# A change to a kernel

A Trainium2 kernel in Tile. Each change is traced through the code before it is run; then its result is given, and at the end why.

## The inputs

From the reference program:

~~~python
D_MODEL = 1024
BATCH = 1
SEQ = 256
DEPTH = 1
GRID_W = 64
CTX_LEN = 256
W_CONV = 1024
CONV_K = 31
W_LRU = 1024
LRU_HEADS = 8
LRU_HEAD_DIM = W_LRU // LRU_HEADS
LRU_CONV_K = 4
LRU_C = 8.0
N_GROUPS = 4
EXPERTS_PER_GROUP = 4
N_EXPERTS = N_GROUPS * EXPERTS_PER_GROUP
TOP_K_IN_GROUP = 2
D_EXPERT = 512
EPS = 1e-6
SPLITS = (W_CONV, 2 * W_CONV, 2 * W_CONV + W_LRU, 2 * W_CONV + 2 * W_LRU, 2 * W_CONV + 2 * W_LRU + D_MODEL)
REC0 = 2 * W_CONV + W_LRU
REC1 = 2 * W_CONV + 2 * W_LRU
IN_COLS = 2 * W_CONV + 2 * W_LRU + 2 * D_MODEL
kernel_name = "hybrid_conformer_rglru_hmoe_prefix_block"
~~~

The reference program's inputs, by name, type and shape:

~~~text
x: float32 [1, 256, 1024]
c: float32 [1, 1024]
ctx: float32 [1, 256, 1024]
c_ctx: float32 [1024]
w_ada: float32 [1, 1024, 6144]
b_ada: float32 [1, 6144]
g_mix: float32 [1, 1024]
w_in: float32 [1, 1024, 6144]
b_in: float32 [1, 6144]
conv_w: float32 [1, 31, 1024]
conv_b: float32 [1, 1024]
ln_g: float32 [1, 1024]
ln_b: float32 [1, 1024]
w_pa: float32 [1, 1024, 1024]
lru_conv_w: float32 [1, 4, 1024]
lru_conv_b: float32 [1, 1024]
w_r_f: float32 [1, 8, 128, 128]
b_r_f: float32 [1, 8, 128]
w_i_f: float32 [1, 8, 128, 128]
b_i_f: float32 [1, 8, 128]
lam_f: float32 [1, 1024]
w_r_b: float32 [1, 8, 128, 128]
b_r_b: float32 [1, 8, 128]
w_i_b: float32 [1, 8, 128, 128]
b_i_b: float32 [1, 8, 128]
lam_b: float32 [1, 1024]
w_pb: float32 [1, 1024, 1024]
w_o: float32 [1, 1024, 1024]
g_ffn: float32 [1, 1024]
w_grp: float32 [1, 1024, 4]
b_grp: float32 [1, 4]
w_er: float32 [1, 1024, 16]
b_er: float32 [1, 16]
w_gate: float32 [1, 16, 1024, 512]
w_up: float32 [1, 16, 1024, 512]
w_down: float32 [1, 16, 512, 1024]
g_final: float32 [1024]
~~~

## The kernel

This version passes the check below. Parts that the changes do not touch are left out, as marked.

~~~python
from contextlib import ExitStack
import concourse.bass as bass
import concourse.tile as tile
from concourse import mybir
from concourse._compat import with_exitstack
F32 = mybir.dt.float32
F32R = mybir.dt.float32r
BF = mybir.dt.bfloat16
I32 = mybir.dt.int32
AF = mybir.ActivationFunctionType
ALU = mybir.AluOpType
AX = mybir.AxisListType
PSUM = bass.MemoryType.PSUM
D = 1024
N = 256
NEXP = 16
FE = 512
EPS = 1e-6
XR0 = 3072
CAP = 64
STATIC = (8, 9, 10, 11)
NB = 15
NT = 8
# ... lines 24 to 38 stand in the diff
@with_exitstack
def hybrid_block(ctx: ExitStack, tc: tile.TileContext, a, out):
    nc = tc.nc
    in_order = [True]
    def io(ins):
        if in_order[0]:
            tc.keep_in_program_order(ins)
        return ins
    V, P, S, T = nc.vector, nc.gpsimd, nc.scalar, nc.tensor
    dma, dma2, dma3 = nc.sync.dma_start, nc.scalar.dma_start, nc.gpsimd.dma_start
    def keep_order(engines, since=0):
        for e in engines:
            before = None
            for ins in nc.cur_bb.bb.instructions[since:]:
                if ins.engine == e.engine:
                    if before is not None:
                        tc.add_manual_dep(ins, before, mybir.DependencyInfo(mybir.DependencyClass.NoSync,
                                                                            mybir.DependencyReason.DATA),
                                          reason="program order")
                    before = ins.name
    def pool(stack, name, side="left", **kw):
        return stack.enter_context(tc.tile_pool(name=name, bufs=1, side=side, **kw))
    cp = pool(ctx, "const")
    bp = pool(ctx, "big")
    wp = pool(ctx, "weights")
    front = ctx.enter_context(ExitStack())
    fp = pool(front, "front")
    ps = ctx.enter_context(tc.tile_pool(name="ps", bufs=1, space=PSUM))
    def big(shape, dt, name):
        return bp.tile(list(shape), dt, name=name, tag="b8", bufs=NB)
    def half(shape, dt=F32, name="t1"):
        return cp.tile(list(shape), dt, name=name, tag="t1", bufs=NS)
    def tmp(shape, dt=F32, name="t2"):
        return cp.tile(list(shape), dt, name=name, tag="t2", bufs=NT)
    def bank(tag, bufs, shape=(128, 512), dt=F32):
        return ps.tile(list(shape), dt, name=tag, tag=tag, bufs=bufs)
    def accum(i):
        return bank(("acca", "accb")[i % 2], 2)
    def misc(shape=(128, 512), dt=F32):
        return bank("misc", 2, shape, dt)
    def side_bank(shape=(128, 512)):
        return bank("side", 2, shape)
    def raw_tile(shape):
        return wp.tile(list(shape), F32, name="raw", tag="raw", bufs=NR)
    def bcast_rows(ap, n):
        return bass.AP(tensor=ap.tensor, offset=ap.offset, ap=[[0, 128], [1, n]])
# ... lines 85 to 89 left out
    io(dma(cc[:, :, 0], a["c"][0].rearrange("(p k) -> p k", k=8)))
    io(dma2(cc[:, :, 1], a["c_ctx"].rearrange("(p k) -> p k", k=8)))
    xin = big([128, 2, D], F32, "xin")
    xv = a["x"][0].rearrange("(b p) d -> p b d", p=128)
    io(dma(xin, xv))
    wada = a["w_ada"][0].rearrange("(p k) c -> p k c", k=8)
    jp = tmp([128, 128], I32, name="jp")
    io(P.iota(jp, pattern=[[1, 128]], base=0, channel_multiplier=-1))
    slots0 = cp.tile([128, 129], F32, name="slots0")
    io(P.iota(slots0, pattern=[[1, 129]], base=0, channel_multiplier=0,
# ... lines 100 to 102 left out
    io(V.tensor_scalar(ident, jp, 0.0, None, op0=ALU.is_equal))
    utri = cp.tile([128, 128], BF, name="utri")
    io(V.tensor_scalar(utri, jp, 0.0, None, op0=ALU.is_gt))
# ... lines 106 to 111 left out
    io(V.memset(inv, 1.0 / D))
# ... lines 113 to 121 left out
    io(S.activation(th, cc, AF.Tanh, scale=0.5))
    sc = fp.tile([128, 8, 32], F32, name="sc")
    io(V.memset(sc, 0.0))
    io(V.scalar_tensor_tensor(th, th, 1.0, cc, op0=ALU.add, op1=ALU.mult))
    io(V.tensor_scalar(sc[:, :, 0:2], th, 0.5, None, op0=ALU.mult))
    adas = tc.dram_tile([2, 4, 512], F32, name="adas")
    ada_w, ada_sum = {}, {}
    def ada_load(n):
        g, k = n // 8 + 1, n % 8
        ada_w[n] = raw_tile([128, 2048])
        dma(ada_w[n], wada[:, k, 2048 * g:2048 * g + 2048])
    def ada_step(n):
        g, k = n // 8, n % 8
        if k == 0:
            ada_sum[g] = misc()
        for j in range(4):
            T.matmul(ada_sum[g][32 * j:32 * j + 32, :], sc[:, k], ada_w[n][:, 512 * j:512 * j + 512],
                     start=(k == 0), stop=(k == 7))
    def ada_store(g):
        arow = tmp([128, 512], name="arow")
        S.activation(arow, ada_sum[g], AF.Copy)
        dma(adas[g], arow.rearrange("(j r) c -> j r c", r=32)[:, 0, :])
    win = a["w_in"][0]
    win_k = win.rearrange("(k p) c -> p k c", p=128)
    wsc, wraw = {}, {}
    rows = big([128, 2, D], F32, "rows")
    VI, NV, small_loads = {}, 0, []
    brows = tmp([12, 512], name="brows")
    rows3 = rows[0:3, 1]
# ... lines 151 to 157 stand in the diff
                     ("brf", a["b_r_f"].rearrange("l h d -> l (h d)")),
                     ("bif", a["b_i_f"].rearrange("l h d -> l (h d)")),
                     ("brb", a["b_r_b"].rearrange("l h d -> l (h d)")),
                     ("bib", a["b_i_b"].rearrange("l h d -> l (h d)"))):
        n = ap.shape[0]
        VI[name] = NV
        small_loads.append((rows[NV:NV + n, 0], ap))
        NV += n
    def some_small(n):
        for dst, src in small_loads[:n]:
            io(dma(dst, src))
        del small_loads[:n]
    def wload(src):
        raw = raw_tile((128, 4, 512))
        io(dma(raw, src))
        return raw
    for s4, c0 in enumerate((1024, 0, 1024, 0)):
        for i in range(2):
            wsc[s4, i] = big([128, 8, 256], F32, "wsc")
            io(dma(wsc[s4, i], wada[:, :, 1024 * i + 256 * s4:1024 * i + 256 * s4 + 256]))
            some_small(2 + 2 * (s4 > 0))
        wraw[c0, s4 // 2] = wload(win_k[:, 4 * (s4 // 2):4 * (s4 // 2) + 4, c0:c0 + 512])
        some_small(2)
    def wload(src):
        raw = raw_tile((128, 4, 512))
        io(dma(raw, src))
        return raw
    MAGIC = 0x5F3759DF
    def rsqrt(m, shape, alloc, e=V):
        y = alloc(shape, "rsy")
        t = alloc(shape, "rst")
        h = alloc(shape, "rsh")
        io(e.tensor_scalar(y.bitcast(I32), m.bitcast(I32), 1, None, op0=ALU.logical_shift_right))
        io(e.tensor_scalar(y.bitcast(I32), y.bitcast(I32), -1, MAGIC, op0=ALU.mult, op1=ALU.add))
        io(e.tensor_scalar(h, m, -0.5, None, op0=ALU.mult))
        n = shape[1]
        for _ in range(3):
            if n == 2:
                for b in range(n):
                    bs = slice(b, b + 1)
                    io(e.scalar_tensor_tensor(t[:, bs], y[:, bs], h[:, bs], y[:, bs], op0=ALU.mult, op1=ALU.mult))
                for b in range(n):
                    bs = slice(b, b + 1)
# ... lines 201 to 208 left out
        io(V.tensor_scalar(m, ssq, EPS, None, op0=ALU.add))
        return rsqrt(m, [128, 2], lambda s, n: cp.tile(s, F32, name=name + n))
    xnT = [big([128, 4, 512], F32, f"xnT{i}") for i in range(2)]
    def norm_scaled(si, src):
        xn = big([128, 2, D], F32, "xn")
        ssq = cp.tile([128, 2], F32, name=f"ssq{si}")
        for b in range(2):
            io(S.activation(xn[:, b], src[:, b], AF.Square, scale=1.0 / 32.0, accum_out=ssq[:, b:b + 1]))
        rs = row_rstd(ssq, f"rm{si}")
        for b in range(2):
            io(S.activation(xn[:, b], src[:, b], AF.Copy, scale=rs[:, b:b + 1]))
        return xn
    def norm_turned(si, xn):
        for b in range(2):
            for h in range(2):
                pt = bank("side" if si == 0 and b else "misc", 2, (128, 4, 128))
                for q in range(4):
                    t = 4 * h + q
                    io(T.transpose(pt[:, q, :], xn[:, b, 128 * t:128 * t + 128], ident))
                c0 = 256 * si + 128 * b
                io(V.tensor_copy(xnT[h][:, :, c0:c0 + 128], pt))
    xn_x = norm_scaled(1, xin)
    hxh, hxl = [], []
    for i in range(2):
        hxh.append(big([128, 4, 512], F32R, f"hxh{i}"))
        hxl.append(big([128, 4, 512], F32R, f"hxl{i}"))
    v3 = fp.tile([128, 8, 3], F32, name="v3")
    mod = fp.tile([128, 2, 2, 8], F32, name="mod")
    gsc = fp.tile([128, 2, 8], F32, name="gsc")
    def modulate(rr, c0, ts):
        hxs = {}
        for t in ts:
            hxs[t] = tmp([128, 256], name="hxt")
            io(V.tensor_scalar(hxs[t], xnT[t // 4][:, t % 4, c0:c0 + 256], gsc[:, rr, t:t + 1], mod[:, 0, rr, t:t + 1],
                               op0=ALU.mult, op1=ALU.add))
# ... lines 244 to 250 stand in the diff
            for k in range(8):
                r = 64 * (k % 2) + 32 * i
                io(T.matmul(pm[r:r + 32, :], sc[:, k], wsc[s4, i][:, k], start=(k < 2), stop=(k > 5)))
        arow = tmp([128, 256], name="arow")
        io(S.copy(arow, pm))
        return arow
    def modulation(s4, arow):
        pa = side_bank((128, 2, 2, 2))
        ts = slice(2 * s4, 2 * s4 + 2)
        for q in range(2):
            io(T.matmul(pa[:, q].rearrange("p i r -> p (i r)"), arow[:, 128 * q:128 * q + 128], rsel,
                        start=True, stop=True))
        io(V.tensor_tensor(mod[:, :, :, ts], pa.rearrange("p q i r -> p i r q"),
                        v3[:, ts, 1:3].rearrange("p q i -> p i q")[:, :, None].to_broadcast([128, 2, 2, 2]), op=ALU.add))
# ... lines 265 to 279 stand in the diff
    def mms(ops, start, stop, w=1):
        first, final = {}, {}
        n = [(i, pr) for i in range(len(ops)) for pr in ((0, 0), (0, 1) if w == 0 else (1, 0))] + \
            [(i, (1, 0) if w == 0 else (0, 1)) for i in range(len(ops))]
        for j, (i, pr) in enumerate(n):
            first.setdefault(id(ops[i][0]), j)
            final[id(ops[i][0])] = j
        for j, (i, pr) in enumerate(n):
            o, l, r = ops[i]
            ins = io(T.matmul(o, l[pr[0]], r[pr[1]], start=start and first[id(o)] == j,
                              stop=stop and final[id(o)] == j))
        return ins
    last = [None]
    def add_bias(o, i, stop=False):
        io(T.matmul(o, bsel[:, i:i + 1].to_broadcast([44, 128]), bhl, start=True, stop=stop))
    def project(act, w, c0, split=False):
        wv = w.rearrange("(k p) c -> p k c", p=128)
        o = [accum(0), accum(1)]
        for h in range(2):
            w = wsplit(wload(wv[:, 4 * h:4 * h + 4, c0:c0 + 512]))
            for bs in ((0,), (1,)) if split and h else ((0, 1),):
                for q in range(2):
                    last[0] = mms([(o[b], [x(4 * h + k, b) for x in act], w[k])
                                   for k in (2 * q, 2 * q + 1) for b in bs],
                                  start=(h + q == 0), stop=(h + q == 2))
        return o
    hx = [lambda kk, b, x=x: x[kk // 4][:, kk % 4, 256 + 128 * b:384 + 128 * b] for x in (hxh, hxl)]
    def cm(t):
        return lambda kk, b: t[:, kk, 128 * b:128 * b + 128]
    def to_cm(src, alt=False):
        pt = bank("side" if alt else "misc", 2, (128, 4, 128))
# ... lines 311 to 317 stand in the diff
        for b in range(2):
            io(S.activation(ts[b], og[c0][b], AF.Tanh, scale=0.5))
        return ts
    def glu_mul(ts, c0):
        for b in range(2):
# ... lines 323 to 341 stand in the diff
    def glu_product(c0, s4):
        mms([(og[c0][b], [x(2 * s4 + k, b) for x in hx], wglu[c0, s4][k]) for k in range(2) for b in range(2)],
            start=False, stop=(s4 == 3))
    wglu = {}
    cols = (1536, XR0, 512, XR0 + 512, 2048, 2560, 5120, 5632, 4096, 4608)
    wraws, wparts, outs = {}, {}, og
    def fetch(n):
        if n < 2 * len(cols):
            h, c0 = n % 2, cols[n // 2]
            wraws[n] = wload(win_k[:, 4 * h:4 * h + 4, c0:c0 + 512])
    def cast(n, q):
        if n < 2 * len(cols):
            wparts[n, q] = wsplit_half(wraws[n], q)
    def product(n, q):
        h, c0 = n % 2, cols[n // 2]
        turned_ = XR0 <= c0 < XR0 + D
        if h + q == 0:
            outs[c0] = [accum(t) for t in range(4 if turned_ else 2)]
            if not turned_:
                for b in range(2):
                    add_bias(outs[c0][b], c0 // 512)
        o, w = outs[c0], wparts[n, q]
        if turned_:
            last[0] = mms([(o[t], [x[:, 128 * t:128 * t + 128] for x in w[k]],
                            (hxh[h][:, 2 * q + k], hxl[h][:, 2 * q + k])) for k in range(2) for t in range(4)],
# ... lines 367 to 371 left out
    for _ in range(WARM0):
        T.matmul(warm[:, 0:128], ident, ident, start=True, stop=True)
    pms = modulation_sums(0)
    pv = side_bank((128, 8, 3))
    for t in range(8):
        io(T.transpose(pv[:, t], rows3[:, 128 * t:128 * t + 128], ident[0:3, 0:3]))
    io(V.tensor_copy(v3, pv))
    io(V.tensor_copy(bhl[0:12, :], brows))
    io(V.tensor_tensor(bhl[32:44, :], brows, bhl[0:12, :].bitcast(F32), op=ALU.subtract))
# ... lines 381 to 401 left out
    ct = big([128, 2, D], F32, "ct")
    dma(ct, a["ctx"][0].rearrange("(b p) d -> p b d", p=128))
    fetch(1)
    modulation(3, pms)
    pv = side_bank((128, 8, 64))
    for t in range(8):
        T.transpose(pv[:, t, 0:NV], rows[0:NV, 0, 128 * t:128 * t + 128], ident[0:NV, 0:NV])
    vt = fp.tile([128, 8, NV], F32, name="vt")
    S.activation(vt, pv[:, :, 0:NV], AF.Copy)
    def vec(name, t, off=0):
        i = VI[name] + off
        return vt[:, t, i:i + 1]
# ... lines 414 to 416 left out
    def constants():
# ... lines 418 to 420 left out
        yield
        V.scalar_tensor_tensor(ab, mx, 2.0, lam, op0=ALU.mult, op1=ALU.add)
        yield
        V.tensor_scalar(ab, ab, 87.0, None, op0=ALU.min)
        yield
        V.memset(sx, 1.0)
        yield
        V.memset(ng, 0.0)
        yield
        for j in range(6, -1, -1):
            st_ = float(2 ** j)
            V.tensor_scalar(gt, ab, st_ * LN2_HI, None, op0=ALU.is_ge)
            yield
            V.scalar_tensor_tensor(ab, gt, -st_ * LN2_HI, ab, op0=ALU.mult, op1=ALU.add)
            yield
            V.scalar_tensor_tensor(ng, gt, st_, ng, op0=ALU.mult, op1=ALU.add)
            yield
            V.tensor_scalar(gt, gt, 2.0 ** -st_ - 1.0, 1.0, op0=ALU.mult, op1=ALU.add)
            yield
            V.tensor_tensor(sx, sx, gt, op=ALU.mult)
            yield
        V.scalar_tensor_tensor(ab, ng, LN2_HI - LN2, ab, op0=ALU.mult, op1=ALU.add)
        yield
        V.tensor_scalar(ee, ab, -1.0 / 10, 1.0, op0=ALU.mult, op1=ALU.add)
        yield
        for j in range(9, 0, -1):
            V.tensor_tensor(ee, ee, ab, op=ALU.mult)
            yield
            V.tensor_scalar(ee, ee, -1.0 / j, 1.0, op0=ALU.mult, op1=ALU.add)
            yield
        V.tensor_tensor(ee, ee, sx, op=ALU.mult)
        yield
        V.tensor_scalar(zz, ee, 2.0, None, op0=ALU.add)
        yield
        V.reciprocal(zz, zz)
        yield
        V.tensor_tensor(zz, zz, ee, op=ALU.mult)
        yield
        V.tensor_tensor(z2, zz, zz, op=ALU.mult)
        yield
        V.tensor_scalar(pol, z2, 1.0 / 17.0, 1.0 / 15.0, op0=ALU.mult, op1=ALU.add)
        yield
        for cf in (13, 11, 9, 7, 5, 3, 1):
            V.tensor_tensor(pol, pol, z2, op=ALU.mult)
            yield
            V.tensor_scalar(pol, pol, 1.0 / cf, None, op0=ALU.add)
            yield
        V.tensor_tensor(pol, pol, zz, op=ALU.mult)
        yield
        V.scalar_tensor_tensor(pol, pol, 2.0, mx, op0=ALU.mult, op1=ALU.add)
        yield
        V.tensor_scalar(n8, pol, -8.0, None, op0=ALU.mult)
        yield
        V.tensor_scalar(p4, pol, 4.0, None, op0=ALU.mult)
        yield
        V.tensor_scalar(lnh, vt[:, :, VI["ln_g"]:VI["ln_g"] + 2], 0.5, None, op0=ALU.mult)
        yield
    consts = constants()
# ... lines 479 to 491 left out
    PAT = "b" * (sum(L0) + sum(L1)) + "r" * NR + "wwww" + "b" * L2
    groups = [("s", 0, 2), ("s", 2, 2)] + [("d", r, 4 if r == 8 else 2) for r in RANKS]
    chunks = []
    for g, (_, _, ne) in enumerate(groups):
        for key, kk in ((0, 8), (1, 8), (2, 4)):
            for h in range(2):
                for i in range(ne):
                    chunks.append((g, key, i, h, kk))
# ... lines 500 to 502 left out
    def chunk_tile(m):
        nxt[1] += 1
        kind = PAT[(nxt[1] - 1) % len(PAT)]
        if kind == "b":
            return big([128, m, 2048 // m], F32, "ew")
        tag, bufs = {"r": ("raw", NR), "w": ("ws", 4)}[kind]
        return wp.tile([128, m, 2048 // m], F32, name="ew", tag=tag, bufs=bufs)
    def load_chunk(p, key, i, h, kk, idx=None):
        m = kk // 2
        t = wt[p, key, i, h] = chunk_tile(m)
        if idx is None:
            src = wex[key][STATIC[groups[p][1] + i]].rearrange("(p k) c -> p k c", k=kk)
            return dma(t, src[:, m * h:m * h + m, :])
        return P.indirect_dma_start(out=t.rearrange("p k c -> p (k c)"), out_offset=None,
                                    in_=wex[key].rearrange("e (r k) c -> (e r) (k c)", k=m),
                                    in_offset=bass.IndirectOffsetOnAxis(ap=idx[:, i, h:h + 1], axis=0))
    def next_items():
# ... lines 520 to 522 left out
        for i in range(2):
# ... lines 524 to 532 left out
            for src, dst in ((posl, pd), (w16, wd)):
                V.tensor_tensor(q, src, sb, op=ALU.mult)
# ... lines 535 to 540 left out
    def load(n, event=None):
        for c in chunks[nxt[0]:nxt[0] + n]:
            kind, r, ne = groups[c[0]]
            ins = load_chunk(*c, idx=None if kind == "s" else idxd[:, r:r + ne])
# ... lines 545 to 547 left out
    yc = big([128, 8, 256], F32, "yc")
    yl = big([128, 8, 256], F32, "yl")
    gT = big([128, 8, 256], F32, "gT")
    wrec = [[a["w_r_f"][0], a["w_i_f"][0]], [a["w_r_b"][0], a["w_i_b"][0]]]
    gws, xrs, xcs, las, lts = {}, {}, {}, {}, {}
    def gate_weights(g):
        gws[g] = big([128, 2, 2, 4, 128], F32, "gw")
        for d in range(2):
            for m in range(2):
                dma(gws[g][:, d, m], wrec[d][m][4 * g:4 * g + 4].rearrange("h i j -> i h j"))
    def branch_in(g):
        o = outs[XR0 + 512 * g]
        xrs[g] = [tmp([128, 2, 256], name="xr") for _ in range(4)]
        for t in range(4):
            S.activation(xrs[g][t].rearrange("p s n -> p (s n)"), o[t], AF.Identity, bias=vec("bxr", 4 * g + t))
    def branch_conv(g):
        xc = xcs[g] = big([128, 4, 2, 256], F32, "xc")
        for t in range(4):
            ct_ = 4 * g + t
            xr = xrs[g][t]
            S.activation(xc[:, t], xr, AF.Identity, scale=vec("lcw", ct_, 2), bias=vec("lcb", ct_))
            for j, (o0, o1) in ((0, (2, 256)), (1, (1, 256)), (3, (0, 255))):
                xo = xc[:, t, :, o0:o1]
                V.scalar_tensor_tensor(xo, xr[:, :, o0 + j - 2:o1 + j - 2], vec("lcw", ct_, j), xo,
                                       op0=ALU.mult, op1=ALU.add)
    def gate_product(g, d, m, t, dst):
        o1 = side_bank()
        T.matmul(o1, gws[g][:, d, m, t], xcs[g][:, t].rearrange("p s n -> p (s n)"), start=True, stop=True)
        i = VI["brf"] + 2 * d + m
        S.activation(dst, o1, AF.Sigmoid, bias=vt[:, 4 * g + t, i:i + 1])
    def decay(g, d, ts):
        if 0 in ts:
            las[g, d] = big([128, 4, 512], F32, "la")
            lts[g, d] = big([128, 4, 512], F32, "lt")
        la, lt = las[g, d], lts[g, d]
        for t in ts:
            gate_product(g, d, 0, t, la[:, t])
            S.activation(lt[:, t], la[:, t], AF.Tanh, scale=p4[:, 4 * g + t, d:d + 1])
    def exps(g, d):
        for t in range(4):
            la = las[g, d][:, t]
            S.activation(la, la, AF.Exp, scale=n8[:, 4 * g + t, d:d + 1])
    def roots(g, d):
# ... lines 591 to 603 stand in the diff
            ct_ = 4 * g + t
            if d == 0:
                hh = tmp([128, 256])
                V.tensor_tensor_scan(hh, la[:, t, 0:256], lt[:, t, 0:256], 0.0, op0=ALU.mult, op1=ALU.add)
                V.tensor_tensor_scan(yl[:, ct_], la[:, t, 256:512], lt[:, t, 256:512], hh[:, 255:256],
                                     op0=ALU.mult, op1=ALU.add)
            else:
                hh = tmp([128, 512])
                V.tensor_tensor_scan(hh[:, 0:256][:, ::-1], la[:, t, 0:256][:, ::-1],
# ... lines 613 to 619 stand in the diff
        if part == 0:
            gel[h] = [tmp([128, 512]) for _ in range(2)]
        for b in range(2):
            q2 = gel[h][b]
            if part == 0:
                S.activation(q2, oy[b], AF.Square)
                P.tensor_scalar(q2, q2, 0.044715, 1.0, op0=ALU.mult, op1=ALU.add)
            if part == 1:
                V.tensor_tensor(q2, q2, oy[b], op=ALU.mult)
            if part == 2:
                S.activation(q2, q2, AF.Tanh, scale=0.7978845608028654)
            if part == 3:
                V.scalar_tensor_tensor(q2, q2, 1.0, oy[b], op0=ALU.add, op1=ALU.mult)
            if part == 4:
                S.activation(gT[:, 4 * h:4 * h + 4, 128 * b:128 * b + 128], to_cm(q2, b == 1), AF.Copy, scale=0.5)
    def gate_end(i, h):
        if i not in tg:
            tg[i] = big([128, 2, D], F32, f"tga{i}")
# ... lines 638 to 660 stand in the diff
            gates[1] = glu_tanh(1536)
        elif part == 1:
            glu_mul(gates[1], 512)
        else:
            glu(1, gates[1])
    parts = ((0, 1), (2, 3))
    actions = {
# ... lines 668 to 674 stand in the diff
    def do(n, i):
        for f, args in todo.get(4 * n + i, ()):
            f(*args)
    traced = len(nc.cur_bb.bb.instructions)
    for n in range(2 * len(cols)):
        fetch(n + 2)
        if n == 1:
# ... lines 682 to 707 stand in the diff
            wr = cp.tile([128, 8, 20], F32, name="wr")
            br20 = cp.tile([128, 20], F32, name="br20")
            for t, ap in ((wr[:, :, 0:4], a["w_grp"][0].rearrange("(k p) c -> p k c", p=128)),
                          (wr[:, :, 4:20], a["w_er"][0].rearrange("(k p) c -> p k c", p=128)),
                          (br20[:, 0:4], bcast_rows(a["b_grp"][0], 4)), (br20[:, 4:20], bcast_rows(a["b_er"][0], 16))):
                after(dma(t, ap), last[0])
        if 2 <= n < 18:
            if n < 17:
                ada_load(n - 1)
            ada_step(n - 2)
        if n in (10, 18):
            ada_store(n // 10 - 1 if n == 10 else 1)
    in_order[0] = False
# ... lines 721 to 728 stand in the diff
        P.tensor_tensor(prods[-1], gT[:, t:t + 2], yl[:, t:t + 2], op=ALU.mult)
    mh = big([128, 8, 256], F32R, "mh")
    ml = big([128, 8, 256], F32R, "ml")
    for t in range(0, 8, 2):
        S.activation(mh[:, t:t + 2], prods[t // 2], AF.Copy)
        P.tensor_tensor(ml[:, t:t + 2], prods[t // 2], mh[:, t:t + 2].bitcast(F32), op=ALU.subtract)
    xt = big([128, 2, D], F32, "xt")
    after(dma(xt, xv), last[0])
    ev_hx = last[0]
    load(sum(L0), ev_hx)
    load(L1[0], ev_hx)
    pmn = misc((128, 256))
    for t in range(8):
        T.matmul(pmn, inv, yc[:, t], start=(t == 0), stop=(t == 7))
    pvr = misc((128, 256))
    for t in range(8):
        V.tensor_tensor(yc[:, t], yc[:, t], pmn, op=ALU.subtract)
        q2 = tmp([128, 256])
        S.activation(q2, yc[:, t], AF.Square)
        T.matmul(pvr, inv, q2, start=(t == 0), stop=(t == 7))
    lm = tmp([128, 256], name="lm")
    V.tensor_scalar(lm, pvr, EPS, None, op0=ALU.add)
    ly = rsqrt(lm, [128, 256], lambda s, n: tmp(s, name=n))
    ah = big([128, 8, 256], F32R, "ah")
    al = big([128, 8, 256], F32R, "al")
    for t in range(8):
        V.tensor_tensor(yc[:, t], yc[:, t], ly, op=ALU.mult)
        w2 = tmp([128, 256])
        S.activation(w2, yc[:, t], AF.Identity, scale=lnh[:, t, 0:1], bias=lnh[:, t, 1:2])
        t2 = tmp([128, 256])
        S.activation(t2, w2, AF.Tanh)
# ... lines 760 to 766 stand in the diff
        ob = project((cm(mh), cm(ml)), a["w_pb"][0], 512 * h)
        load(L1[1 + h], last[0])
        for b in range(2):
            V.scalar_tensor_tensor(mg[:, b, hs], tg[1][:, b, hs], 1.0, ob[b], op0=ALU.add, op1=ALU.mult)
    ev_pb = last[0]
    adv = adas.rearrange("g j c -> (g j c)")
    rw1 = big([128, 2, D], F32, "rw1")
    gt1, sc2 = rw1[:, 0], rw1[:, 1]
    gt2 = cp.tile([128, D], F32, name="gt2")
    rows6, brow6, gain6 = (tmp([6, 512], name=n) for n in ("rows6", "brow6", "gain6"))
    V.memset(gain6, 1.0)
    after(dma(gain6[4:6], a["g_ffn"][0].rearrange("(h c) -> h c", c=512)), ev_pb)
    bada = a["b_ada"][0, 2048:6144]
    for i, r in enumerate((0, 3, 2)):
        for dst, src in ((brow6, bada), (rows6, adv)):
            after(dma(dst[2 * i:2 * i + 2], src[1024 * r:1024 * r + 1024].rearrange("(h c) -> h c", c=512)), ev_pb)
    one6 = cp.tile([6, 1], F32, name="one6")
    V.tensor_tensor(one6, ident[0:6, 4:5], ident[0:6, 5:6], op=ALU.add)
    V.tensor_tensor(rows6, rows6, brow6, op=ALU.add)
    V.scalar_tensor_tensor(rows6, rows6, one6, gain6, op0=ALU.add, op1=ALU.mult)
    S.activation(bhl[0:6, :], rows6, AF.Copy)
    V.tensor_tensor(bhl[32:38, :], rows6, bhl[0:6, :].bitcast(F32), op=ALU.subtract)
    for i, dst in enumerate((gt1, gt2, sc2)):
        for h in range(2):
            po = side_bank()
# ... lines 792 to 794 left out
    after(dma(gf8, a["g_final"].rearrange("(k c) -> k c", c=128)), ev_pb)
    sh8 = cp.tile([128, 8], F32, name="sh8")
    shb = cp.tile([128, 8], F32, name="shb")
    for dst, src in ((shb, bada), (sh8, adv)):
        after(dma(dst, src[1024:2048].rearrange("(p k) -> p k", k=8)), ev_pb)
    V.tensor_tensor(sh8, sh8, shb, op=ALU.add)
    shk = tmp([8, 128], name="shk")
    shkb = tmp([8, 128], name="shkb")
    for dst, src in ((shkb, bada), (shk, adv)):
        after(dma(dst, src[1024:2048].rearrange("(k p) -> k p", p=128)), ev_pb)
    V.tensor_tensor(shk, shk, shkb, op=ALU.add)
    psh = side_bank((128, 8))
    T.transpose(psh, shk, ident[0:8, 0:8])
    shT = cp.tile([128, 8], F32, name="shT")
    V.tensor_copy(shT, psh)
    psr = side_bank((128, 20))
    for k in range(8):
        T.matmul(psr, shT[:, k:k + 1].to_broadcast([128, 128]), wr[:, k], start=(k == 0), stop=(k == 7))
    V.tensor_tensor(br20, br20, psr, op=ALU.add)
    gh = big([128, 8, 256], F32R, "gh")
    gl = big([128, 8, 256], F32R, "gl")
    for h in range(2):
        hs = slice(512 * h, 512 * h + 512)
        oa = project((cm(ah), cm(al)), a["w_pa"][0], 512 * h)
        load(L1[3 + h], last[0])
        for b in range(2):
# ... lines 821 to 824 left out
            S.activation(t3, to_cm(mg[:, b, hs]), AF.Copy, scale=0.5)
            sl = (slice(None), slice(4 * h, 4 * h + 4), slice(128 * b, 128 * b + 128))
            S.activation(gh[sl], t3, AF.Copy)
            V.tensor_tensor(gl[sl], t3, gh[sl].bitcast(F32), op=ALU.subtract)
    ssq2 = cp.tile([128, 2, 2], F32, name="ssq2")
    xsh = big([128, 2, 8, 128], F32R, "xsh")
    xsl = big([128, 2, 8, 128], F32R, "xsl")
    lg20 = cp.tile([128, 2, 20], F32, name="lg20")
    def stay_warm(n):
        t = accum(1)
        for _ in range(n):
            tc.keep_in_program_order(T.matmul(t[:, 0:128], ident, ident, start=True, stop=True))
    plg = [None, None]
    for h in range(2):
        hs = slice(512 * h, 512 * h + 512)
        oo = project((cm(gh), cm(gl)), a["w_o"][0], 512 * h, split=True)
        for b in range(2):
# ... lines 842 to 848 left out
            S.activation(t2, xt[:, b, hs], AF.Square, scale=1.0 / 32.0, accum_out=ssq2[:, b, h:h + 1])
            if h == 0:
                plg[b] = side_bank((128, 20))
            else:
                stay_warm(WARM[b])
            for k in range(4 * h, 4 * h + 4):
                tc.keep_in_program_order(T.matmul(plg[b], xsT[:, k % 4], wr[:, k], start=(k == 0), stop=(k == 7)))
            xk = xs.rearrange("t (p k) -> t k p", k=8)
            ps_ = slice(64 * h, 64 * h + 64)
            S.activation(xsh[:, b, :, ps_], xk, AF.Copy)
            P.tensor_tensor(xsl[:, b, :, ps_], xk, xsh[:, b, :, ps_].bitcast(F32), op=ALU.subtract)
    front.close()
    ep = pool(ctx, "experts")
    eps.append(ep)
# ... lines 863 to 871 left out
    def small(shape, name, dt=F32):
        return rp.tile([128] + shape, dt, name=name)
    def onehot(dst, at, n):
        m = at.shape[2]
# ... lines 876 to 881 left out
    def gather(dst, sg, ns, kb, first=False):
        pr = side_bank((128, ns))
        for b in range(2):
            ins = T.matmul(pr, r2s[b].to_broadcast([128, 128]), sg[:, b].bitcast(F32), start=(b == 0), stop=(b == 1))
# ... lines 886 to 889 left out
        for k0 in range(0, 8, kb):
            pt = bank("accb", 2, (128, kb, ns)) if first and k0 // kb % 2 else misc((128, kb, ns))
            for k in range(k0, k0 + kb):
                i = 0
                for b in range(2):
                    for src in (xsh, xsl):
                        ins = T.matmul(pt[:, k - k0], src[:, b, k, :], sg[:, b], start=(i == 0), stop=(i == 3))
# ... lines 897 to 900 left out
            for k in range(k0, k0 + kb):
                S.activation(dst[:, k], dst[:, k], AF.Identity, bias=sh8[:, k:k + 1])
    def gathered(*parts, first=False):
        sg = tmp([128, 2, 256], F32R, name="sg")
        c = 0
        for at, n in parts:
            onehot(sg[:, :, c:c + n * at.shape[2]], at, n)
            c += n * at.shape[2]
        hg = big([128, 8, 256], F32, "hg")
        gather(hg, sg, 256, 2, first)
        return sg, hg
# ... lines 912 to 918 left out
    pin(V.tensor_tensor(rk, rk, eq, op=ALU.add))
    place = small([10, 4], "place")
    pin(V.tensor_reduce(place, rk, op=ALU.add, axis=AX.X))
# ... lines 922 to 930 left out
    pc = side_bank((128, 3, 16))
    stay_warm(WARM[2])
    tc.keep_in_program_order(T.matmul(pc[:, 0], utri, mk16[:, 0], start=True, stop=True))
    tc.keep_in_program_order(T.matmul(pc[:, 1], onesb, mk16[:, 0], start=True, stop=False))
    tc.keep_in_program_order(T.matmul(pc[:, 1], utri, mk16[:, 1], start=False, stop=True))
    tc.keep_in_program_order(T.matmul(pc[:, 2], onesb, mk16[:, 0], start=True, stop=False))
    tc.keep_in_program_order(T.matmul(pc[:, 2], onesb, mk16[:, 1], start=False, stop=True))
# ... lines 938 to 943 left out
    V.tensor_reduce(gmx, gl4, op=ALU.max, axis=AX.X)
    gd = small([2, 4], "gd")
    V.tensor_tensor(gd, gl4, gmx[:, :, None].to_broadcast([128, 2, 4]), op=ALU.subtract)
    S.activation(gd, gd, AF.Tanh, scale=-0.5)
    V.tensor_scalar(gd, gd, 1.0, None, op0=ALU.add)
    V.reciprocal(gd, gd)
    pg = small([2], "pg")
    V.tensor_reduce(pg, gd, op=ALU.add, axis=AX.X)
    V.tensor_scalar(pg, pg, 2.0, -4.0, op0=ALU.mult, op1=ALU.add)
    V.reciprocal(pg, pg)
    V.tensor_scalar(pg, pg, 0.25, None, op0=ALU.mult)
# ... lines 955 to 959 left out
    V.tensor_reduce(dd, es, op=ALU.add, axis=AX.X)
    S.activation(dd, dd, AF.Tanh, scale=-0.5)
    V.tensor_tensor(sgn, sgn, dd[:, :, :, None].to_broadcast(e44), op=ALU.mult)
    V.tensor_tensor(sgn, two[:, :, 1:5], sgn, op=ALU.subtract)
# ... lines 964 to 968 left out
    P.iota(iota16, pattern=[[1, 16]], base=-16, channel_multiplier=0, allow_small_or_imprecise_dtypes=True)
    row0 = ep.tile([128, 2], F32, name="row0")
    P.iota(row0, pattern=[[1, 2]], base=4096, channel_multiplier=2, allow_small_or_imprecise_dtypes=True)
# ... lines 972 to 981 left out
    V.tensor_reduce(rank, gr, op=ALU.add, axis=AX.X)
# ... lines 983 to 994 left out
    for src, dsts in ((pos, ((posd[:, :, 0:2], 0), (posd[:, :, 4:14], 2))), (w16, ((wd12, 0),))):
        V.tensor_tensor(sq, selb, src[:, :, None].to_broadcast([128, 2, 12, 16]), op=ALU.mult)
        for dst, r in dsts:
            V.tensor_reduce(dst, sq[:, :, r:r + dst.shape[2]], op=ALU.add, axis=AX.X)
    V.tensor_scalar(posd[:, :, 2:4], posd[:, :, 0:2], -float(CAP), None, op0=ALU.add)
    done = small([16], "done")
    V.tensor_scalar(done, rank, 2.0, float(CAP), op0=ALU.is_lt, op1=ALU.mult)
    V.tensor_scalar(done, done, float(CAP), None, op0=ALU.add)
    few = small([16], "few")
    for r, d in ((8.0, -float(CAP // 2)), (12.0, float(CAP // 2))):
        V.tensor_scalar(few, rank, r, d, op0=ALU.is_ge, op1=ALU.mult)
        V.tensor_tensor(done, done, few, op=ALU.add)
    rem = ep.tile([128, 16], F32, name="rem")
    V.tensor_tensor(rem, pc[:, 2], done, op=ALU.subtract)
    posl = ep.tile([128, 2, 16], F32, name="posl")
    V.tensor_tensor(posl, pos, done[:, None].to_broadcast([128, 2, 16]), op=ALU.subtract)
# ... lines 1011 to 1019 left out
    gfin = pool(ctx, "late").tile([128, D], F32, name="gfin")
    def count(i):
        return nc.values_load(cint[0:1, i:i + 1], min_val=0, max_val=N)
    def to_slots(st, sg):
        pst = misc((128, 2, 128))
        for b in range(2):
            T.transpose(pst[:, b, :], sg[:, b].bitcast(F32), ident)
        V.tensor_copy(st, pst)
    def swiglu(t1, ac, g, u, n):
        S.activation(t1[:n], g, AF.Tanh, scale=0.5)
# ... lines 1030 to 1032 left out
    def scatter(od, st, ws, sums):
        yvs = [tmp([128, 512], name="yv") for _ in range(2)] if sums else [None, None]
        for c in range(2):
# ... lines 1036 to 1039 left out
            if not sums:
                yh, yl = (tmp([128, 512], F32R, name=n) for n in ("yh", "yl"))
                S.activation(yh, yv, AF.Copy)
                V.tensor_tensor(yl, yv, yh.bitcast(F32), op=ALU.subtract)
                add(c, [(st, yh), (st, yl)])
# ... lines 1045 to 1049 left out
    def add(c, ops):
        cs = slice(512 * c, 512 * c + 512)
        for b in range(2):
            po = side_bank()
            for i, (s_, y) in enumerate(ops):
                T.matmul(po, s_[:, b, :], y, start=(i == 0), stop=(i == len(ops) - 1))
            V.tensor_tensor(xt[:, b, cs], xt[:, b, cs], po, op=ALU.add)
    ssq3 = cp.tile([128, 2, 2], F32, name="ssq3")
    def square(b, h):
        t2 = tmp([128, 512])
        S.activation(t2, xt[:, b, 512 * h:512 * h + 512], AF.Square, scale=1.0 / 32.0, accum_out=ssq3[:, b, h:h + 1])
    def up(p, ne, key, sls):
        o = [accum(j) for j in range(len(sls))]
        n = 128 // ne
        for k in range(8):
            for j, sl in enumerate(sls):
                for i in range(ne):
                    T.matmul(o[j][n * i:n * i + n, :], sl(i, k), wt[p, key, i, k // 4][:, k % 4, :],
# ... lines 1068 to 1071 left out
    def down(p, ne, at, final=True):
        od = [accum(1), accum(1)]
        n = 128 // ne
        for h in range(2):
            for c in range(2):
                for k in (2 * h, 2 * h + 1):
                    for i in range(ne):
                        T.matmul(od[c][n * i:n * i + n, :], at[:, k, n * i:n * i + n],
# ... lines 1080 to 1083 left out
    def turned(ac, n):
        pt = misc((128, 4, 128))
        for q in range(4):
            T.transpose(pt[:, q, :n], ac[:n, q, :], ident[:n, :n])
        return pt[:, :, :n]
    def slot_weights(sg, w):
        ne = w.shape[2]
        n = 128 // ne
        ws = eps[0].tile([128, 1], F32, name="ws", tag="ws", bufs=3)
        pw = side_bank((128, ne))
        for b in range(2):
            T.matmul(pw, sg[:, b].bitcast(F32), w[:, b], start=(b == 0), stop=(b == 1))
# ... lines 1096 to 1098 left out
    def run(p, ne, sls):
        acs = []
        for og, ou in zip(up(p, ne, 0, sls), up(p, ne, 1, sls)):
            t1, ac = tmp([128, 512], name="t1"), tmp([128, 4, 128], name="ac")
            swiglu(t1, ac, og, ou, 128)
            acs.append(ac)
        return acs
    def finish(p, ne, ac, sg, ws, final=True, sums=False):
# ... lines 1107 to 1109 left out
        to_slots(st, sg)
# ... lines 1111 to 1113 left out
    def extra_pair():
        pd, wd, idx = next_items()
        sg, hg = gathered((pd, C2))
        s2 = tmp([128, 2, 2, CAP], F32R, name="s2")
        V.tensor_copy(s2, sg.rearrange("t b (i s) -> t b i s", i=2)[:, :, :, 0:CAP].bitcast(F32))
# ... lines 1119 to 1124 left out
    def group(p, parts):
        kind, r, ne = groups[p]
        w = (wst if kind == "s" else wd12)[:, :, r:r + ne]
        acs = run(p, ne, [columns(hg, c, 128 // ne, 128 // ne) for _, hg, c in parts])
        def rest():
            for j, (sg, _, c) in enumerate(parts):
                sl = sg[:, :, c:c + 128]
                finish(p, ne, acs[j], sl, slot_weights(sl, w), j == len(parts) - 1,
                       p + 1 == len(groups) and j == len(parts) - 1)
# ... lines 1134 to 1141 left out
    def parts_of(p):
        kind, r, _ = groups[p]
        key, c = slot_of[kind, r]
        if key not in made:
            made[key] = gathered(*places[key])
        return [(*made[key], x) for x in ((0, C2) if (kind, r) == ("d", 0) else (c,))]
    def gains():
        for h in range(2):
            pg_ = side_bank()
            for k in range(4):
                T.matmul(pg_[:, 128 * k:128 * k + 128], ident[0:8, 4 * h + k:4 * h + k + 1].to_broadcast([8, 128]), gf8,
                         start=True, stop=True)
            S.activation(gfin[:, 512 * h:512 * h + 512], pg_, AF.Copy)
    parts = parts_of(0)
    for p in range(len(groups)):
        then = group(p, parts)
        if p + 1 == len(groups):
            gains()
            then()
        else:
            parts = parts_of(p + 1)
            then()
    with tc.If(count(0) > 0):
        extra_pair()
        with tc.If(count(0) > 2):
            extra_pair()
            with tc.If(count(0) > 4):
                extra_pair()
                with tc.If(count(0) > 6):
                    extra_pair()
    ms3 = cp.tile([128, 2], F32, name="ms3")
    V.scalar_tensor_tensor(ms3, ssq3[:, :, 0], EPS, ssq3[:, :, 1], op0=ALU.add, op1=ALU.add)
    ov_ = out[0].rearrange("(b p) d -> p b d", p=128)
    xg = [tmp([128, 512], name="xg") for _ in range(4)]
    for h in range(2):
        hs = slice(512 * h, 512 * h + 512)
        P.tensor_tensor(xg[h], xt[:, 0, hs], gfin[:, hs], op=ALU.mult)
    r3 = rsqrt(ms3, [128, 2], lambda s, n: cp.tile(s, F32, name="r3" + n))
    for h in range(2):
        hs = slice(512 * h, 512 * h + 512)
        V.scalar_tensor_tensor(xg[2 + h], xt[:, 1, hs], r3[:, 1:2], gfin[:, hs], op0=ALU.mult, op1=ALU.mult)
# ... lines 1183 to 1189 stand in the diff
def kernel(**inputs):
    import numpy as _np
    import concourse.bacc as _bacc
    from concourse.bass_utils import run_bass_kernel_spmd as _run
    nc = _bacc.Bacc("TRN2", target_bir_lowering=False, num_devices=1)
    arrays, aps = {}, {}
    for name in _INS:
# ... lines 1197 to 1202 stand in the diff
    r = _run(nc, [arrays], core_ids=[0])
    return r.results[0]["out_0_dram"]
~~~

## The check

Each version is built for the chip and then run in the instruction-level simulator with its race detector on. The run must end, and the outputs must be finite and agree with the reference within bounds. A version can fail by a data race, a semaphore race, a deadlock, NaN or inf, wrong values, a read of memory that it has not written, or a refusal by the build. The simulator fills memory that was never written with NaN and refuses most reads of bytes that still belong to an earlier tile. Tile gives a tile its slot at its first write; tiles of one tag take their slots in the order in which the code first writes them, while other ready work may be reordered; a deadlock over slots is found when the kernel is built.

## Change 1, to the kernel above

~~~diff
--- before.py
+++ after.py
@@ -24,15 +24,13 @@
 NS = 2
 WARM = (4, 4, 8, 3)
 NR = 3
+ROW = 96
 L0 = (1, 1)
 L1 = (2, 1, 1, 0, 4)
 L2 = 1
 WARM0 = 36
-PLAN = "4:Z 7:V 17:X0 18:C0 22:R000 23:R010 24:U 24:R001 25:G 29:E00 29:R011 29:E01 30:Q00 31:Q01 31:X1 32:I011 34:I000 36:C1 36:I001 37:S000 39:I010 39:N00 40:S001 42:R100 43:R101 43:R110 44:S011 44:R111 45:N01 45:S010 46:N02 46:E11 48:N03 49:N04 50:N10 50:N11 50:E10 52:N12 52:Q10 53:N13 56:I100 57:Q11 58:I101 60:T10 61:N14 61:S101 62:S100 64:I111 65:T11 68:I110 70:S111 71:S110 78:T00"
+PLAN = "4:Z 4:W0 5:F0 6:F1 7:V 9:W1 9:K0 9:F2 12:K1 12:F3 15:K2 17:X0 18:C0 18:K3 21:W2 22:R000 23:R010 24:U 24:R001 25:G 25:F4 25:F5 26:W3 28:K4 28:F6 29:E00 29:R011 29:E01 30:Q00 30:K5 30:F7 31:Q01 31:X1 32:I011 32:K6 34:I000 35:K7 36:C1 36:I001 37:S000 39:I010 39:N00 40:S001 42:R100 43:R101 43:R110 44:S011 44:R111 45:N01 45:S010 46:N02 46:E11 48:N03 49:N04 50:N10 50:N11 50:E10 52:N12 52:Q10 53:N13 56:I100 57:Q11 58:I101 60:T10 61:N14 61:S101 62:S100 64:I111 65:T11 68:I110 70:S111 71:S110 78:T00"
 GW1 = 9
-FILL = (0, 15, 27, 0, 8, 0, 44, 32, 1, 0, 17, 7, 17, 6, 23, 0, 16, 5, 28, 9)
-SHARE = ((0, 0), (0, 0), (0, 0), (0, 0), (1, 1), (0, 0), (0, 0), (1, 2), (1, 0), (2, 0), (0, 0), (0, 0), (2, 2), (0, 0), (2, 1), (1, 1), (1, 1), (1, 0), (2, 0), (0, 2), (2, 2))
-DRIVE = (('10', '00'), ('00', '00'), ('00', '00'), ('00', '00'))
 RANKS = (2, 4, 0, 8, 6)
 LN2 = 0.6931471805599453
 LN2_HI = 355.0 / 512.0
@@ -151,7 +149,7 @@
     small_loads.append((rows3[0:1], a["g_mix"]))
     small_loads.append((rows3[1:3], a["b_ada"][0, 0:2048].rearrange("(r c) -> r c", c=D)))
     small_loads.append((brows, a["b_in"][0].rearrange("(r c) -> r c", c=512)))
-    for name, ap in (("conv_w", a["conv_w"][0]), ("conv_b", a["conv_b"]), ("ln_g", a["ln_g"]),
+    for name, ap in (("conv_b", a["conv_b"]), ("ln_g", a["ln_g"]),
                      ("ln_b", a["ln_b"]), ("lcw", a["lru_conv_w"][0]), ("lcb", a["lru_conv_b"]),
                      ("bxr", a["b_in"][:, XR0:XR0 + D]),
                      ("lam_f", a["lam_f"]), ("lam_b", a["lam_b"]),
@@ -244,7 +242,7 @@
             io(S.activation(hxh[t // 4][:, t % 4, c0:c0 + 256], hxs[t], AF.Copy))
         for t in ts:
             hi, lo = (x[t // 4][:, t % 4, c0:c0 + 256] for x in (hxh, hxl))
-            io((P if rr and t % 2 else V).tensor_tensor(lo, hxs[t], hi.bitcast(F32), op=ALU.subtract))
+            io(V.tensor_tensor(lo, hxs[t], hi.bitcast(F32), op=ALU.subtract))
     def modulation_sums(s4):
         pm = misc((128, 256))
         for i in range(2):
@@ -265,15 +263,11 @@
         io(V.scalar_tensor_tensor(gsc[:, :, ts], mod[:, 1, :, ts], 1.0,
                                v3[:, None, ts, 0].to_broadcast([128, 2, 2]), op0=ALU.add, op1=ALU.mult))
         modulate(0, 256, (2 * s4, 2 * s4 + 1))
-    lo_share = [(1, 1)]
     def wsplit_half(raw, q):
         w = wp.tile([128, 2, 2, 512], F32R, name="ws", tag="ws", bufs=4)
         src = raw[:, 2 * q:2 * q + 2]
         S.activation(w[:, 0], src, AF.Copy)
-        n = lo_share[0][q]
-        for e, ks in ((V, slice(0, n)), (P, slice(n, 2))):
-            if ks.stop > ks.start:
-                io(e.tensor_tensor(w[:, 1, ks], src[:, ks], w[:, 0, ks].bitcast(F32), op=ALU.subtract))
+        io(V.tensor_tensor(w[:, 1], src, w[:, 0].bitcast(F32), op=ALU.subtract))
         return [(w[:, 0, k], w[:, 1, k]) for k in range(2)]
     def wsplit(raw):
         return wsplit_half(raw, 0) + wsplit_half(raw, 1)
@@ -311,7 +305,26 @@
         for q in range(4):
             T.transpose(pt[:, q, :], src[:, 128 * q:128 * q + 128], ident)
         return pt
-    zpad = []
+    zd = tc.dram_tile([2, 128, 4, 4 * ROW], F32, name="zd")
+    z4s, csw, cps = {}, {}, {}
+    def conv_fetch(t):
+        z4s[t] = big([128, 4, 4 * ROW], F32, "z4")
+        src = zd[t // 4, :, t % 4, 0:4 * ROW - 4].rearrange("(i c) x -> c i x", i=4)
+        for r in range(4):
+            dma3(z4s[t][32 * r:32 * r + 32, :, 0:4 * ROW - 4], bass.AP(tensor=src.tensor, offset=src.offset + r, ap=src.ap))
+    def conv_weights(u):
+        csw[u] = big([128, 2, 4, 8, 32], F32, "csw")
+        dma(csw[u], a["conv_s"][:, 2 * u:2 * u + 2])
+    def conv(t):
+        if t % 2 == 0:
+            cps[t // 2] = side_bank((128, 2, 256))
+        o = cps[t // 2][:, t % 2]
+        z = z4s[t].rearrange("p i (r w) -> p i r w", r=4)
+        for m in range(8):
+            for i in range(4):
+                T.matmul(o[32 * i:32 * i + 32], csw[t // 2][:, t % 2, i, m], z[:, i, :, 4 * m:4 * m + 64],
+                         start=(m == 0), stop=(m == 7))
+        S.activation(yc[:, t], o, AF.Identity, bias=vec("conv_b", t))
     og = {}
     def glu_tanh(c0):
         ts = [tmp([128, 512]) for _ in range(2)]
@@ -323,19 +336,15 @@
             io(V.scalar_tensor_tensor(ts[b], ts[b], 1.0, og[c0][b], op0=ALU.add, op1=ALU.mult))
     zs = []
     def pads(h):
-        zs.append(big([128, 4, 4, 94], F32, f"zpad{h}"))
+        zs.append(big([128, 4, 4, ROW], F32, f"zpad{h}"))
         P.memset(zs[h][:, :, :, 0:15], 0.0)
-        P.memset(zs[h][:, :, :, 79:94], 0.0)
+        P.memset(zs[h][:, :, :, 79:ROW], 0.0)
     def glu(h, ts):
         z = zs[h]
         for b in range(2):
             S.activation(z[:, :, 2 * b:2 * b + 2, 15:79],
                          to_cm(ts[b], b == 1).rearrange("p q (r w) -> p q r w", r=2), AF.Copy, scale=0.5)
-        zpad.append(z)
-        for q in range(4):
-            t = 4 * h + q
-            S.activation(yc[:, t].rearrange("p (r w) -> p r w", r=4), z[:, q, :, 0:64], AF.Identity,
-                         scale=vec("conv_w", t, 0), bias=vec("conv_b", t))
+        dma3(zd[h], z.rearrange("p q r w -> p q (r w)"))
     def glu_split(c0, h):
         for q in range(2):
             wglu[c0, 2 * h + q] = wsplit_half(wraw[c0, h], q)
@@ -591,13 +600,12 @@
         S.activation(lts[g, d], lts[g, d], AF.Sqrt)
     def drive(g, d, ts):
         la, lt, xc = las[g, d], lts[g, d], xcs[g]
-        e1, e2 = ((P, V)[int(x)] for x in DRIVE[2 * g + d][ts[0] // 2])
         for t in ts:
             sg = tmp([128, 512])
             gate_product(g, d, 1, t, sg)
-            e1.tensor_tensor(sg, sg, xc[:, t].rearrange("p s n -> p (s n)"), op=ALU.mult)
+            V.tensor_tensor(sg, sg, xc[:, t].rearrange("p s n -> p (s n)"), op=ALU.mult)
             V.scalar_tensor_tensor(lt[:, t], la[:, t], 1.0, lt[:, t], op0=ALU.add, op1=ALU.mult)
-            e2.tensor_tensor(lt[:, t], lt[:, t], sg, op=ALU.mult)
+            V.tensor_tensor(lt[:, t], lt[:, t], sg, op=ALU.mult)
     def scan(g, d, ts):
         la, lt = las[g, d], lts[g, d]
         for t in ts:
@@ -613,7 +621,7 @@
                                      lt[:, t, 0:256][:, ::-1], 0.0, op0=ALU.mult, op1=ALU.add)
                 V.tensor_tensor_scan(hh[:, 256:512][:, ::-1], la[:, t, 256:512][:, ::-1],
                                      lt[:, t, 256:512][:, ::-1], hh[:, 0:1], op0=ALU.mult, op1=ALU.add)
-                P.tensor_tensor(yl[:, ct_], yl[:, ct_], hh[:, 256:512], op=ALU.add)
+                V.tensor_tensor(yl[:, ct_], yl[:, ct_], hh[:, 256:512], op=ALU.add)
     gel, tg = {}, {}
     def gelu(h, part):
         oy = outs[2048 + 512 * h]
@@ -638,23 +646,6 @@
         og = outs[4096 + 1024 * i + 512 * h]
         for b in range(2):
             S.activation(tg[i][:, b, 512 * h:512 * h + 512], og[b], AF.Tanh, scale=0.5)
-    def taps():
-        for h in range(2):
-            for j in range(1, 31):
-                for t in range(4 * h, 4 * h + 4):
-                    while h >= len(zpad):
-                        yield False
-                    yo = yc[:, t].rearrange("p (r w) -> p r w", r=4)
-                    V.scalar_tensor_tensor(yo, zpad[h][:, t % 4, :, j:j + 64], vec("conv_w", t, j), yo,
-                                           op0=ALU.mult, op1=ALU.add)
-                    yield True
-    conv = taps()
-    def fill(n, i):
-        k = (FILL[n] + 3 - i) // 4
-        while k > 0 and next(conv, False):
-            k -= 1
-            for _ in range(3):
-                next(consts, None)
     gates = {}
     def glu1(part):
         if part == 0:
@@ -668,7 +659,8 @@
         "V": lambda: glu1(0), "U": lambda: glu1(1), "G": lambda: glu1(2), "Z": lambda: glu(0, gs),
         "X": branch_in, "C": branch_conv, "E": exps, "Q": roots, "N": gelu, "T": gate_end,
         "R": lambda g, d, i: decay(g, d, parts[i]), "I": lambda g, d, i: drive(g, d, parts[i]),
-        "S": lambda g, d, i: scan(g, d, parts[i])}
+        "S": lambda g, d, i: scan(g, d, parts[i]),
+        "F": conv_fetch, "W": conv_weights, "K": conv}
     todo = {}
     for where, what in (w.split(":") for w in PLAN.split()):
         todo.setdefault(int(where), []).append((actions[what[0]], [int(x) for x in what[1:]]))
@@ -682,26 +674,21 @@
             ada_load(0)
         if n == 2:
             gate_weights(0)
-        if n == 4:
-            for _ in consts:
-                pass
+        if n < 4:
+            for _ in range(23):
+                next(consts, None)
         if n == 5:
             pads(1)
         if n == GW1:
             gate_weights(1)
-        lo_share[0] = SHARE[n]
         do(n, 0)
-        fill(n, 0)
         cast(n + 1, 0)
         do(n, 1)
-        fill(n, 1)
         product(n, 0)
         cast(n + 1, 1)
         do(n, 2)
-        fill(n, 2)
         product(n, 1)
         do(n, 3)
-        fill(n, 3)
         if n == 0:
             pads(0)
             context_rows()
@@ -721,8 +708,6 @@
     keep_order((T, S, nc.sync))
     keep_order((V, P), traced)
     gate_end(0, 1)
-    for _ in conv:
-        pass
     prods = []
     for t in range(0, 8, 2):
         prods.append(tmp([128, 2, 256]))
@@ -760,7 +745,6 @@
         V.scalar_tensor_tensor(t2, t2, 1.0, w2, op0=ALU.add, op1=ALU.mult)
         S.activation(ah[:, t], t2, AF.Copy)
         P.tensor_tensor(al[:, t], t2, ah[:, t].bitcast(F32), op=ALU.subtract)
-    lo_share[0] = (2, 0)
     mg = tg[1]
     for h in range(2):
         hs = slice(512 * h, 512 * h + 512)
@@ -1183,7 +1167,7 @@
         dma(ov_[:, 1, hs], xg[2 + h])
         S.activation(xg[h], xg[h], AF.Copy, scale=r3[:, 0:1])
         dma2(ov_[:, 0, hs], xg[h])
-_INS = ["x", "c", "ctx", "c_ctx", "w_ada", "b_ada", "g_mix", "w_in", "b_in", "conv_w", "conv_b", "ln_g", "ln_b",
+_INS = ["x", "c", "ctx", "c_ctx", "w_ada", "b_ada", "g_mix", "w_in", "b_in", "conv_b", "ln_g", "ln_b",
         "w_pa", "lru_conv_w", "lru_conv_b", "w_r_f", "b_r_f", "w_i_f", "b_i_f", "lam_f", "w_r_b", "b_r_b",
         "w_i_b", "b_i_b", "lam_b", "w_pb", "w_o", "g_ffn", "w_grp", "b_grp", "w_er", "b_er", "w_gate", "w_up",
         "w_down", "g_final"]
@@ -1197,6 +1181,15 @@
         v = _np.ascontiguousarray(inputs[name])
         arrays[f"in_{name}_dram"] = v
         aps[name] = nc.dram_tensor(f"in_{name}_dram", v.shape, mybir.dt.from_np(v.dtype), kind="ExternalInput").ap()
+    cw = _np.zeros((4, 32, 8, 4, 8, 32), _np.float32)
+    taps = _np.zeros((32, D), _np.float32)
+    taps[:31] = inputs["conv_w"][0]
+    taps = taps.reshape(8, 4, 8, 4, 32)
+    for c in range(32):
+        cw[:, c, :, :, :, c] = taps[..., c].transpose(1, 2, 3, 0)
+    cw = cw.reshape(128, 8, 4, 8, 32)
+    arrays["in_conv_s_dram"] = cw
+    aps["conv_s"] = nc.dram_tensor("in_conv_s_dram", cw.shape, F32, kind="ExternalInput").ap()
     out = nc.dram_tensor("out_0_dram", (1, N, D), F32, kind="ExternalOutput").ap()
     with tile.TileContext(nc, schedule_with_timeline_sim=True) as tc:
         hybrid_block(tc, aps, out)
~~~

### Trace

1. The hunks in order.
 - Constants: `ROW = 96` is added, `FILL`, `SHARE` and `DRIVE` go, and `PLAN` gains W0-W3, F0-F7 and K0-K7.
 - `conv_w` leaves `small_loads`, so `NV` shrinks.
 - `modulate`, `wsplit_half`, `drive` and the `yl` add move work from P to V.
 - New: DRAM tile `zd`, tiles `z4` and `csw` (tag `b8`), and PSUM tiles `cps` (tag `side`).
 - `zpad` becomes 96 wide, and `glu` stores it by `dma3`.
 - `taps`, `fill` and the final drain of `conv` go. `consts` now advances 23 steps in each trip `n < 4`.
 - The host builds `conv_s`, and `_INS` loses `conv_w`.

2. Does any removed name survive? `lo_share`, `zpad`, `fill`, `SHARE`, `DRIVE` and the `conv` iterator have no printed use left. `vec("conv_w", ...)` stood only in `glu` and `taps`. Closed for the printed lines.

3. Rows of vectors: the 12 remaining names give 1+1+1+4+1+1+1+1+1+1+1+1 = 15 rows. `small_loads` holds 3 + 12 = 15 entries. The calls take 2+2+2 for `s4 = 0` and then 4+4+2 per later `s4`, so all are issued by `s4 = 1`. The transposes read `rows[0:NV, 0]`, exactly the rows loaded.

4. Is `consts` exhausted before `p4` is read at 22? Printed yields: 5 up to `ng`, 35 in the loop of 7, then 2, then 18, then 6 to `pol`, 14, and 5 more ending at `lnh`: 85. The three unseen lines can add little. Four trips of 23 give 92 by n = 3, while R000 runs at n = 5. Enough.

5. Are the bytes of `z` all written? `pads` clears columns 0:15 and 79:96, and `glu` fills 15:79 for both b. The store `dma3(zd[h], z.rearrange("p q r w -> p q (r w)"))` moves [128, 4, 384] to the same shape. No NaN leaves by this path.

6. `conv_fetch`: the source slice is [128, 380], split to (c 32, i 4, x 380). Its offset moves by r = 0..3, so it reads columns r..r+379, at most 383, inside the row. The destination is `[32 * r:32 * r + 32, :, 0:380]`, shape [32, 4, 380], with partitions stepped through dim 0 alone. Columns 380:384 of `z4` stay unwritten. Does the matmul read them? The highest read is row 3, m = 7: 288 + 28 + 63 = 379. It stops one short of the hole.

7. Does the hand-made `bass.AP(tensor=src.tensor, ...)` keep its order behind the store? It carries the same tensor object with true offsets, and access history is what gives the RAW edge. The Trainium skill says a DMA that reads what an earlier DMA wrote must wait on its semaphore, queue order being no substitute; here that wait rests on the tracked `zd`. Nothing printed strips the tensor from the view. This remains a residual risk.

8. Arithmetic of the taps. Partition 32r + c of `z4` holds channel 32i + c at x + r, so m reaches tap j = 4m + r. On the host `taps.reshape(8, 4, 8, 4, 32)` is (m, r, t, i, c); `taps[..., c].transpose(1, 2, 3, 0)` is (r, t, i, m). The left side `cw[:, c, :, :, :, c]` has dims (r, t, i, m). First trip c = 0 fills output column 0 from input row 0, and the last does the same for 31. Tap 31 has zero weight; it meets column at most 28+63+3 = 94, a cleared pad, so 0 times a finite number. Output position w uses column w + j, as the old `zpad[h][:, t % 4, :, j:j + 64]` did, and `conv_b` is added once. Values agree.

9. Operands: stationary `csw[...][:, t % 2, i, m]` is [128, 32], moving `z[:, i, :, 4m:4m+64]` is [128, 4, 64], output `o[32 * i:32 * i + 32]` is [32, 256]; all are F32. Column starts 0, 32, 64, 96 are legal, and 256 columns fit a bank. Is a 3-D moving view against a flat output refused? Both count 256 elements, and each has its own pattern. No printed line shows a dimension check; a little doubt stays with the builder.

10. Accumulation: within one t, the four i groups lie in four quadrants, and `start=(m == 0)` clears only its own bank × quadrant, as the PSUM page measures. K1 then starts in the same bank as K0, but K0's group has ended, and clearing bits leaves data. S reading half 0 while T writes half 1 would be a collision; one tile in one bank is what Tile's same-bank tracking serializes.

11. Does holding `cps` starve `side`? K4 (28) to K5 (30) has R011 between, two side banks; K6 (32) to K7 (35) has I000, two more. One slot remains, and each gate bank is released by its own activation before the next is written. Slots come from a free pool, so the remaining one is reused; no cycle.

12. Slots of `b8`, 15 of them. At 23: hxh and hxl 4, `gws0`, `yc`, `xc0`, `la`/`lt` 4 make 11, plus `zs1` and `csw2` = 13. At 25 F4 and F5 make 15, and `zs1` goes once its store lands, which F4 waits for anyway: 14. W3 at 26: 15. K4 at 28 frees `z4[4]`, then F6: 15. K5 at 30 frees `z4[5]` and `csw2`: 13; F7: 14. K6 and K7 leave 11. At 36-37 `gws1`, `xc1` and `yl` give 14. Could a hidden tile of this tag be live and break the fifteen? The passing version at 37 holds those 14 plus `zs1`, so it already fills 15, and a slot wait there would only delay. Even if F6 waited, it would wait for K4 or an earlier release, none behind F6.

13. Queue order: P holds the glu store, then F0, F1; T's K0 at 9 follows them. F2 at 9 needs a free slot, and early on about 11 are in use. F4 stands after G in `PLAN`, and 25 precedes K4. W0 at 4, W1 at 9, W2 at 21 and W3 at 26 each precede their K. All K0-K7 finish by 35, before `yc` is read after the loop.

14. V instead of P: `w[:, 1]`, `lo`, `sg`, `lt` and `yl` are all SBUF at partition 0, two inputs in the same quadrant, legal. `ROW` makes the pad 6144 bytes, below the 8 KiB slot; `csw` is 2·4·8·32·4 = 8192 bytes, the slot exactly.

15. Weighing: no fault is found on any printed line. The riskiest new access is the fetch from `zd` through a hand-built pattern, closed by `tensor=src.tensor`, which leaves it tied to the tile that `dma3(zd[h], ...)` writes. Next come the mixed matmul shapes and the exactly full `b8` tag. The forecast is a pass.

Verdict before the run: it passes the check (chance of passing: 72 in 100).

### Result

The version passed the check. It also gave the right result on a Trainium2 chip.

## Why change 1 passed

A near version produced NaN or inf:

~~~text
NonfiniteError: zd_181 has 128 nan elements, 0.26041666666666663%
~~~

From that version to this one:

~~~diff
--- before.py
+++ after.py
@@ -306,11 +306,11 @@
             T.transpose(pt[:, q, :], src[:, 128 * q:128 * q + 128], ident)
         return pt
-    zd = tc.dram_tile([2, 128, 4, 4 * ROW + 8], F32, name="zd")
+    zd = tc.dram_tile([2, 128, 4, 4 * ROW], F32, name="zd")
     z4s, csw, cps = {}, {}, {}
     def conv_fetch(t):
         z4s[t] = big([128, 4, 4 * ROW], F32, "z4")
-        src = zd[t // 4, :, t % 4, 0:4 * ROW].rearrange("(i c) x -> c i x", i=4)
+        src = zd[t // 4, :, t % 4, 0:4 * ROW - 4].rearrange("(i c) x -> c i x", i=4)
         for r in range(4):
-            dma3(z4s[t][32 * r:32 * r + 32], bass.AP(tensor=src.tensor, offset=src.offset + r, ap=src.ap))
+            dma3(z4s[t][32 * r:32 * r + 32, :, 0:4 * ROW - 4], bass.AP(tensor=src.tensor, offset=src.offset + r, ap=src.ap))
     def conv_weights(u):
         csw[u] = big([128, 2, 4, 8, 32], F32, "csw")
@@ -345,5 +345,5 @@
             S.activation(z[:, :, 2 * b:2 * b + 2, 15:79],
                          to_cm(ts[b], b == 1).rearrange("p q (r w) -> p q r w", r=2), AF.Copy, scale=0.5)
-        dma3(zd[h, :, :, 0:4 * ROW], z.rearrange("p q r w -> p q (r w)"))
+        dma3(zd[h], z.rearrange("p q r w -> p q (r w)"))
     def glu_split(c0, h):
         for q in range(2):
~~~

The place most easily broken is `conv_fetch`, which shifts its source by `r` columns through a hand-built pattern. It holds because every byte it reads was written. `pads` clears columns 0:15 and 79:ROW, `glu` fills 15:79, and `dma3(zd[h], ...)` stores all 384 columns of each row. The slice `0:4 * ROW - 4` is 380 wide, so the copy shifted by r = 3 ends at column 382. The four `z4` columns left unwritten, 380 to 383, are not read: the highest matmul column is 288 + 28 + 63 = 379.

The near version shows what this prevents. Its `zd` rows had `4 * ROW + 8` = 392 columns, the store filled `0:4 * ROW`, and the fetch took 384 columns from offset r. At r = 1 that reaches column 384, which nothing writes. The message fits: 128 elements at 0.2604% means 49152 in all, which is 32 × 4 × 384, one fetch, with one NaN in each of its 128 rows. That r = 1 is the fetch meant is likely, since the message names only `zd_181`.

The rule comes from the check: the simulator fills unwritten memory with NaN. By the same count those NaN columns would have landed in `z4` beyond 379, unread by the matmuls; the near version on a chip: not run.

The trace in hindsight. The forecast was right. Steps 5 and 6 decided it: every column of `zd` is written, the shifted fetch stays inside the row, and the matmul stops at 379. Step 6's "at most 383" is a loose bound; with r = 3 the last column is 3 + 379 = 382. Step 15 names `tensor=src.tensor` as the closing line, but the near version had that too and failed; of the lines that differ (the width of `zd`, the slice, the destination and the store), the 380-wide slice alone keeps every fetch within the 384 columns that both versions store. The result settles the doubts of step 7 (ordering behind the store), step 9 (3-D moving view against a flat output) and step 12 (slots of `b8`). Steps 4 and 12 rested partly on left-out lines, and step 13's "about 11" was an estimate.

To carry over. When a change copies rows through a scratch DRAM tile and reads them back at shifted offsets, compute the last column of the largest shift and check that the store wrote it. Then check that the columns left unfilled in the destination are not read.
